# A change to a kernel

A Trainium2 kernel in raw Bass. Each change is traced through the code before it is run; then its result is given, and at the end why.

## The inputs

From the reference program:

~~~python
D_MODEL = 1024
BATCH = 1
SEQ = 512
DEPTH = 1
GRID_W = 64
NA_WIDTH = D_MODEL // 2
NA_HEADS = 8
NA_HEAD_DIM = NA_WIDTH // NA_HEADS
WIN_ROWS_MAX = 8
WIN_COLS = 16
POOL_WIDTH = D_MODEL - NA_WIDTH
POOL_WINDOWS = (2, 4, 8, 16)
POOL_GROUPS = len(POOL_WINDOWS)
POOL_GROUP_DIM = POOL_WIDTH // POOL_GROUPS
MIX_WIDTH = NA_WIDTH + POOL_WIDTH
IN_WIDTH = 3 * NA_WIDTH + POOL_WIDTH
D_FF = -(-8 * D_MODEL // (3 * 256)) * 256
EPS = 1e-6
HEAD_DIM = 64
N_HEADS = 8
N_KV_HEADS = 2
GROUP = N_HEADS // N_KV_HEADS
WINDOW = 128
BLOCK = 128
ATTN_SCALE = HEAD_DIM ** -0.5
ATTN_WIDTH = N_HEADS * HEAD_DIM
KV_WIDTH = N_KV_HEADS * HEAD_DIM
CONV_GROUPS = 8
CONV_WIDTH = CONV_GROUPS * 64
CONV_K = 3
IN_WIDTH_2 = ATTN_WIDTH + 2 * KV_WIDTH + 3 * CONV_WIDTH + 2 * D_MODEL
D_FF_2 = 2816
FFN_CONV_K = 3
NORM_EPS = 1e-5
_drawn_inputs = setup_inputs
def setup_inputs(seed=0):
    out = dict(first_inputs(seed))
    for name, value in second_inputs(seed + 1).items():
        if name != "x":
            out[name + "_2"] = value
    return out
def setup_inputs(seed=0):
    import zlib
    import numpy as np
    out = dict(_drawn_inputs(seed))
    spreads = {}
    factors = {'norm1_g': 3.579,
     'q_norm_g': 8.0,
     'k_norm_g': 8.0,
     'rpb': 5.164,
     'pool_scale': 4.05,
     'norm2_g': 3.542,
     'mix_norm_2': 3.828,
     'b_in_2': 3.375,
     'sinks_2': 64.0,
     'ffn_norm_2': 23.24,
     'final_norm_2': 7.721}
    for name, (base, spread) in spreads.items():
        noise = np.random.default_rng([zlib.crc32(name.encode()), seed]).standard_normal(out[name].shape)
        drawn = base * np.exp(spread * noise) if base else spread * noise
        out[name] = __import__('jax').numpy.asarray(drawn.astype(out[name].dtype))
    for name, factor in factors.items():
        out[name] = (out[name] * factor).astype(out[name].dtype)
    return out
~~~

## The kernel

This version passes the check below. Parts that the changes do not touch are left out, as marked.

~~~python
from contextlib import ExitStack
import concourse.bass as bass
from concourse import mybir
ALU = mybir.AluOpType
ACT = mybir.ActivationFunctionType
F32 = mybir.dt.float32
F32R = mybir.dt.float32r
AX_X = mybir.AxisListType.X
P = 128
MASKED = -1e30
def two_blocks(
    nc, x, norm1_g, w_in, q_norm_g, k_norm_g, rpb, w_pool, pool_scale, w_out, norm2_g, w_gate, w_up,
    w_down, mix_norm_2, w_in_2, b_in_2, sinks_2, conv_w_2, w_attn_branch_2, w_conv_branch_2,
    w_out_2, ffn_norm_2, w_up_2, ffn_conv_w_2, w_down_2, final_norm_2, out,
):
    T, D = x.shape[1], x.shape[2]
# ... lines 17 to 19 left out
    FC = F // P
# ... lines 21 to 23 left out
    HEADS, HD = 8, 64
    GRID = 64
    ROWS = T // GRID
    RB, CB = rpb.shape[2], rpb.shape[3]
    UNITS = 16
# ... lines 29 to 39 left out
    with ExitStack() as ctx:
        def sb(name, shape, dt=F32):
            return ctx.enter_context(nc.sbuf_tensor(name, shape, dt))
        def sem(name):
            return ctx.enter_context(nc.semaphore(name))
        ps = ctx.enter_context(nc.psum_tensor("ps", [P, 8, 512], F32))
        xT = sb("xT", [P, KC * T])
        h_hi = sb("h_hi", [P, KC * T], F32R)
        h_lo = sb("h_lo", [P, KC * T], F32R)
        g_hi = sb("g_hi", [P, KC * T], F32R)
        g_lo = sb("g_lo", [P, KC * T], F32R)
        w_stage = sb("w_stage", [P, 2, 2 * HALF])
        w_hi = sb("w_hi", [P, 2, 2 * HALF], F32R)
        w_lo = sb("w_lo", [P, 2, 2 * HALF], F32R)
        rs = sb("rs", [P, T])
        rms = sb("rms", [P, T])
        sq_sum = sb("sq_sum", [P, T])
        sq = sb("sq", [P, 2, T])
        ident = sb("ident", [P, P])
        ones = sb("ones", [P, P])
        ones_r = sb("ones_r", [P, P], F32R)
# ... lines 61 to 67 stand in the diff
        exp_sum = sb("exp_sum", [P, 2, 2])
        exp_sink = sb("exp_sink", [P, 2, 2])
        exp_all = sb("exp_all", [P, 2, 2])
        inv_sum = sb("inv_sum", [P, 2, 2])
        edge = sb("edge", [P, 2, 2, 8])
        y_sq = sb("y_sq", [P, 3, NT])
        y_bias = sb("y_bias", [P, NT])
        rms_col = sb("rms_col", [P, NT])
        rs_col = sb("rs_col", [P, NT])
        vec_rows = sb("vec_rows", [P, 3, P])
        x_sq = sb("x_sq", [P, NT])
        head_rows = sb("head_rows", [P, P], F32R)
        head_cols = sb("head_cols", [P, 32])
        qk_scale = sb("qk_scale", [P, 2])
        mid = sb("mid", [P, 14400])
# ... lines 83 to 114 left out
        PAD = 8
        U = T + 2 * PAD
        u_pad = mid[:, 12288:12288 + 2 * U].rearrange("p (b s) -> p b s", b=2)
        win = mid[:, 12288 + 2 * U:12288 + 4 * U].rearrange("p (b s) -> p b s", b=2)
        v_t = u_pad
        sq_start = mid[:, 6144:10240].rearrange("p (t d) -> p t d", t=NT)
        BR = 256
        BIAS_ROWS = [(c, 0, (ROWS - 1) * CB + 24) if c < 8 else (c, 8, (ROWS - 1) * CB + 23) for c in range(16)]
        bias_in = mid[:, 10240:10240 + HEADS * BR].rearrange("p (h s) -> p h s", h=HEADS)
        def qk_scratch(c):
            return (win[:, 0, 0:T], win[:, 1, 0:T], rms[:, :], sq_sum[:, :])[c % 4]
        qk_root = rms
        qk_parts = [g[:, 3 * T:4 * T] for g in (g_hi, g_lo)]
        sum_parts = [g[:, 7 * T:8 * T] for g in (g_hi, g_lo)]
        q2 = mid[:, 0:2048].rearrange("p (a t) -> p a t", a=4)
# ... lines 130 to 136 stand in the diff
        CZ = T + 4
        cz = mid[:, 10240:10240 + 2 * CZ].rearrange("p (b s) -> p b s", b=2)
        cy = mid[:, 11272:12296].rearrange("p (b s) -> p b s", b=2)
        cx = mid[:, 12296:13320].rearrange("p (b s) -> p b s", b=2)
        merged = mid[:, 0:4096]
        branch = mid[:, 4096:5120].rearrange("p (b s) -> p b s", b=2)
        gates = mid[:, 5120:6144].rearrange("p (b s) -> p b s", b=2)
        gain_row = mid[:, 0:D]
        y_out = mid[:, 4096:8192].rearrange("p (t d) -> p t d", t=NT)
        f_in = mid[:, 8400:8400 + 4 * CZ].rearrange("p (b s) -> p b s", b=4)
        f_cv = mid[:, 10464:10464 + 4 * T].rearrange("p (b s) -> p b s", b=4)
# ... lines 148 to 165 left out
        edge_ready = sem("edge_ready")
        mask_ready = sem("mask_ready")
# ... lines 168 to 186 left out
        qk_inverted = sem("qk_inverted")
        qk_high = sem("qk_high")
        qk_low = sem("qk_low")
        qk_spread = sem("qk_spread")
        head_rows_step = sem("head_rows_step")
        qk_ready = sem("qk_ready")
# ... lines 193 to 198 stand in the diff
        sum_ready = sem("sum_ready")
        inv_ready = sem("inv_ready")
        probs_ready = sem("probs_ready")
        probs_turned = sem("probs_turned")
        pt_ready = sem("pt_ready")
        pv_done = sem("pv_done")
        heads_hi = sem("heads_hi")
        heads_ready = sem("heads_ready")
        pads_cleared = sem("pads_cleared")
        win_step = sem("win_step")
        pool_in = sem("pool_in")
        pool_mm = sem("pool_mm")
        pool_hi = sem("pool_hi")
# ... lines 212 to 263 left out
        def beside(first, count, units):
            steps = [(n, m, k) for n in range(first, first + count) for m in range(2)
# ... lines 266 to 282 left out
        for count in (4, 4, 4, 3, 3, 3, 3, 2, 2, 2, 2, 2, 2, 0, 0, 0, 0, 0, 0):
# ... lines 284 to 299 left out
        CONV_PART = {IN2 + 3: (0, 0), IN2 + 4: (1, 0), IN2 + 5: (2, 0),
                     IN2 + 6: (1, 1), IN2 + 7: (2, 1), IN2 + 8: (0, 1)}
        def ends(part):
            return [u for u, steps in enumerate(BESIDE2) for n, m, k in steps
                    if CONV_PART[n][0] == part and k == KC - 2]
# ... lines 305 to 310 stand in the diff
            return all(u not in units for units in DVE_TURNS.values())
        def pe_turns(u):
            return sum(by_pe(v) for v in range(u))
        def unit1(u):
            return 2 * (u // 4) + u % 2, ((3, 0), (1, 2))[u // 2 % 2]
        def keys1(b):
            return (b - 1, b) if b else (0, 3)
        def unit2(u):
            return 2 * (u // 4) + u % 2, ((0, 1), (2, 3))[u // 2 % 2]
        assert (PANELS - 1) % 2 == 0
        LAST = PANELS - D // 256
        def y_bank(t, half):
            return ps[:, 4 * (1 - half) + t, :]
# ... lines 324 to 330 left out
        def rows_up(ap, dim):
            dims = [list(d) for d in ap.ap]
            offset = ap.offset + (ROWS - 1) * dims[dim][0]
            dims[dim][0] = -dims[dim][0]
            return bass.AP(ap.tensor, offset, dims)
        def inner_q(ap):
            return rows_up(ap[:, P:T].rearrange("p (b c w) -> p b w c", b=3, c=16), 2)
        def border_q(ap):
# ... lines 339 to 346 stand in the diff
            def load_x(q):
                c = slice(q * QC * P, (q + 1) * QC * P)
                sp.dma_start(x_in[:, :, c], x[0, :, c].rearrange("(t p) c -> p t c", p=P)).then_inc(x_landed[q], 16)
            def load(n, s, srcs, chunks=KC):
                for m, src in enumerate(srcs):
# ... lines 352 to 356 left out
            def cols(w, c):
                return w[:, bass.ds(c, P)]
# ... lines 359 to 381 left out
            for c, j, count in BIAS_ROWS:
                sp.dma_start(bias_in[c * ROWS:(c + 1) * ROWS, :, j:j + count],
                             bass.AP(rpb.tensor, rpb.offset + 7 - c + j,
                                     [[CB, ROWS], [RB * CB, HEADS], [1, count]])).then_inc(bias_landed, 16)
# ... lines 386 to 425 left out
        def _(pool):
            def select(ap, in_, base, pattern, mult, cmp=ALU.is_ge, fill=MASKED):
                return pool.affine_select(out=ap, in_=in_, compare_op=cmp, fill=fill, base=base,
                                          pattern=pattern, channel_multiplier=mult)
            def low_part(n, s):
                for m in range(2):
                    pool.wait_ge(w_hi_ready, 2 * n + m + 1)
                    c = slice(m * HALF, (m + 1) * HALF)
                    pool.tensor_tensor(w_lo[:, s, c], w_stage[:, s, c], low_of(w_hi[:, s, c]),
                                       ALU.subtract).then_inc(w_lo_ready, 1)
            pool.memset(ident[:, :], 0.0).then_inc(const_step, 1)
            pool.wait_ge(const_step, 1)
            select(ident[:, :], ident[:, :], 0, [[-1, P]], 1, ALU.not_equal, 1.0).then_inc(const_step, 1)
# ... lines 439 to 443 left out
            for q in range(QUARTERS):
                last = q == QUARTERS - 1
                for m in range(2):
                    pool.wait_ge(w_hi_ready if last else first_hi, m + 1 if last else 2 * q + m + 1)
                    c = first_cols(q, m)
                    pool.tensor_tensor(w_lo[:, 0, c], w_stage[:, 0, c], low_of(w_hi[:, 0, c]),
                                       ALU.subtract).then_inc(w_lo_ready if last else first_lo, 1)
            def bias_tables(h):
# ... lines 452 to 459 left out
                select(o[3], edges, -P // 2, [[0, ROWS], [0, 16]], 1).then_inc(bias_ready, 1)
# ... lines 461 to 470 left out
            for g in range(4):
                w = 1 << g
                if w < 8:
                    pool.memset(inv_edge[:, g, 0, w:8], 0.5 / w)
                pool.memset(inv_edge[:, g, 1, 0:9 - w], 0.5 / w)
                for i in range(w):
# ... lines 477 to 489 stand in the diff
                    low_part(2 * i + j, j)
            low_part(PANELS - 1, (PANELS - 1) % 2)
        @block.scalar
        def _(act):
            tile, r, src = vec_loads[0]
            act.dma_start(vec_rows[r:r + src.shape[0], tile, :], src).then_inc(norm1_landed, 16)
            def wait_apart(signal, value):
                act.wait_ge(signal, value)
                act.sem_inc(waits_passed, 1)
            def high_part(n, s, m, read=None):
# ... lines 500 to 505 left out
                act.activation(w_hi[:, s, c], w_stage[:, s, c], ACT.Copy).then_inc(w_hi_ready, 1)
# ... lines 507 to 510 left out
            def norm_chunk(r, m, par, gain):
                act.activation(chunk(h_hi, m), chunk(xT, m), ACT.Copy, scale=col(gain, m)).then_inc(x_scaled, 1)
# ... lines 513 to 522 left out
            act.activation(eps[:, 2:3], eps[:, 0:1], ACT.Copy, scale=float(HD)).then_inc(eps_ready, 1)
            act.wait_ge(norm1_ready, 1)
            def x_squares(t):
# ... lines 526 to 528 left out
                act.activation(sq_start[:, t, :], x_in[:, t, :], ACT.Square,
                               accum_out=x_sq[:, t:t + 1]).then_inc(x_squared, 1)
            for m in range(KC):
                act.wait_ge(x_ready, m + 1)
                act.activation(chunk(h_hi, m), chunk(xT, m), ACT.Copy, scale=col("norm1", m)).then_inc(x_scaled, 1)
# ... lines 534 to 537 left out
                act.activation(w_hi[:, 0, c], w_stage[:, 0, c], ACT.Copy).then_inc(w_hi_ready if last else first_hi, 1)
# ... lines 539 to 554 left out
            def root_high(half):
                act.wait_ge(qk_inverted, half + 1)
                act.activation(qk_parts[0], qk_root[:, :], ACT.Copy).then_inc(qk_high, 1)
# ... lines 558 to 560 left out
                qk_squares(c)
            ahead(1, 1)
            qk_roots(0)
            ahead(2, 0, [0])
            root_high(0)
            ahead(2, 0, [1])
# ... lines 567 to 576 stand in the diff
                    act.wait_ge(pv_done, u - 1)
                act.activation(pt[:, u % 2, :], ps[:, 6, :], ACT.Copy).then_inc(pt_ready, 1)
            for u in range(SPAN):
                if u == UNITS - 1:
                    copy_pt(u - 2, pt1)
                if u < UNITS:
                    exps(u, p1)
                if u == Q_TAKE_AT:
                    for c in (4, 6):
                        qk_squares(c)
                if u == K_TAKE_AT:
# ... lines 588 to 591 left out
                if 2 <= u < UNITS + 2 and u != UNITS - 1 and by_pe(u - 2):
                    copy_pt(u - 2, pt1)
                if u == ROOTS_AT + 1:
                    root_high(1)
                if u >= 6 and u % 4 == 2:
                    a = (u - 6) // 4
                    act.wait_ge(pv_done, 4 * a + 4)
                    act.activation(inner(chunk(g_hi, a)), inner_q(ps[:, 7, :]), ACT.Copy)
                    act.activation(border(chunk(g_hi, a)), border_q(ps[:, 7, :]), ACT.Copy).then_inc(heads_hi, 1)
# ... lines 601 to 608 left out
            def update_norm(n0, r, gain):
# ... lines 610 to 618 left out
                act.activation(sum_parts[0], sq_sum[:, :], ACT.Copy).then_inc(sum_high, 1)
            def ffn(base, r, second):
                done = FC if second else 0
                for gi, (n0, nd, f0, nf) in enumerate(ffn_plan(base)):
                    if gi == 0:
                        norm_root(r)
                    with act.Fori(0, nf // 2) as i:
                        for j in range(2):
# ... lines 627 to 632 left out
                            if second:
                                c = f0 + j + 2 * i
                                act.activation(gate, f_in[:, j, 2:2 + T], ACT.Copy,
                                               scale=col("fconv2", c)).then_inc(f_tap_act, 1)
                                wait_apart(evacuated, 2 * n + 2)
                                act.activation(up, f_in[:, 2 + j, 2:2 + T], ACT.Copy,
                                               scale=col("fconv2", c + FC)).then_inc(f_tap_act, 1)
# ... lines 640 to 642 left out
                            act.activation(chunk(g_hi, 2 * i + j), up, ACT.Copy).then_inc(f_hi, 1)
# ... lines 644 to 655 left out
            for n in range(3):
                ahead(IN2 + n, (IN2 + n) % 2)
                for m in range(2):
                    j = 2 * n + m
                    add_bias(q2[:, j, :] if j < 4 else (k2[:, 0, :] if j == 4 else v2_t), IN2 + n, m, j)
            ahead(IN2 + 3, (IN2 + 3) % 2)
            for u in range(SPAN + AFTER):
                g = UNITS + u
                if u < UNITS:
# ... lines 665 to 672 stand in the diff
                    act.activation(chunk(g_hi, a), ps[:, 7, :], ACT.Copy).then_inc(heads_hi, 1)
                for c, at in enumerate(CONV_AT):
                    if u == at[0]:
                        act.wait_ge(cz_ready, c + 1)
                        act.activation(cy[:, c % 2, :], cz[:, c % 2, 2:2 + T], ACT.Copy,
                                       scale=col("conv", 8 + c)).then_inc(tap_act, 1)
                    elif u == at[2]:
                        act.wait_ge(conv_gated, c + 1)
                        act.activation(chunk(g_hi, 4 + c), cy[:, c % 2, :], ACT.Copy).then_inc(conv_hi, 1)
                for n, m, k in BESIDE2[u]:
                    if k == KC - 2:
                        ahead(n, n % 2, [m])
                        part, half = CONV_PART[n]
# ... lines 686 to 694 left out
            def merged_high(m):
                act.wait_ge(mix_step, 3 * m + 3)
                act.activation(chunk(g_hi, m), chunk(merged, m), ACT.Copy).then_inc(merged_hi, 1)
# ... lines 698 to 712 left out
            def y_squares(part, t):
                half, c = Y_PARTS[part]
                act.wait_ge(y_part[part], t + 1)
                act.activation(y_out[:, t, y_half(half)][:, c], y_bank(t, half)[:, c], ACT.Square,
                               scale=float(D) ** -0.5, accum_out=y_sq[:, part, t:t + 1])\
                   .then_inc(y_squared[part], 1)
# ... lines 719 to 722 left out
            for t in range(NT):
# ... lines 724 to 726 left out
                act.activation(sq[:, t % 2, :], y_out[:, t, y_half(0)], ACT.Square, scale=float(D) ** -0.5,
                               accum_out=y_sq[:, 0, t:t + 1]).then_inc(y_squared[0], 1)
# ... lines 729 to 744 left out
        def _(dve):
            def take_in(n, m, par, out):
                dve.wait_ge(mm_done, 2 * n + m + 1)
                dve.tensor_tensor(out, bank(par, m), rs[:, :], ALU.mult).then_inc(evacuated, 1)
# ... lines 749 to 777 left out
            for a in range(4):
                ins = dve.memset(low_of(head_rows[32 * a:32 * a + 2, HD:P]), 1.0)
            ins.then_inc(head_rows_step, 1)
            dve.wait_ge(head_rows_step, 2)
            for a in range(4):
                dve.memset(low_of(head_rows[32 * a:32 * a + 1, HD:P]), 0.0)
                ins = dve.memset(low_of(head_rows[32 * a:32 * a + 1, 0:HD]), 1.0)
            ins.then_inc(head_rows_step, 1)
            dve.wait_ge(norm1_turned, 1)
            dve.tensor_copy(vec[:, 0:KC], ps[:, 5, 0:KC]).then_inc(norm1_ready, 1)
            def x_take(m):
                dve.wait_ge(x_turned, m + 1)
                dve.tensor_copy(chunk(xT, m), ps[:, m % 4, :]).then_inc(x_ready, 1)
# ... lines 791 to 800 left out
            for t in range(NT):
                dve.wait_ge(x_squared, t + 1)
                dve.tensor_scalar(sq_sum[:, t * P:(t + 1) * P], ident[:, :], x_sq[:, t:t + 1], None,
                                  ALU.mult).then_inc(sq_added, 1)
            norm_factor(0)
            def q_take(c):
# ... lines 807 to 810 left out
                dve.tensor_tensor(border_q(qk_chunk(c)), border(b), border(rs[:, :]),
                                  ALU.mult).then_inc(evacuated, 1)
# ... lines 813 to 817 left out
            def root_low(half):
                dve.wait_ge(qk_high, half + 1)
                dve.tensor_tensor(qk_parts[1], qk_root[:, :], low_of(qk_parts[0]), ALU.subtract).then_inc(qk_low, 1)
            def qk_norm(c):
                dve.wait_ge(qk_spread, c + 1)
                dve.scalar_tensor_tensor(qk_chunk(c), qk_chunk(c), col(QK[c][0]), qk_bank(c),
                                         ALU.mult, ALU.mult).then_inc(qk_ready, 1)
            def v_take(n, m):
                if n == 5:
                    dve.wait_ge(v_ready, m + 1)
                dve.wait_ge(mm_done, 2 * n + m + 1)
                dve.tensor_tensor(v_t[:, m, 0:T].rearrange("p (j w c) -> p j w c", j=4, c=16),
                                  by_chunk(bank(n, m)), by_chunk(rs[:, :]), ALU.mult).then_inc(evacuated, 1)
            def turn_blocks(out, in_, quarters=range(4)):
                for i in quarters:
                    for j in range(4):
                        ins = dve.transpose(
# ... lines 835 to 837 left out
            def v_turn(a, quarters=range(4)):
                dve.wait_ge(evacuated, 2 * 2 + a + 1)
                ins = turn_blocks(v1[:, :, a * P:(a + 1) * P], v_t[:, a, 0:T], quarters)
                if 3 in quarters:
                    ins.then_inc(v_ready, 1)
            def v_copy(a):
                dve.wait_ge(v_turned, a - 1)
                dve.tensor_copy(v1[:, :, a * P:(a + 1) * P],
                                v_bank(a).rearrange("p (j c) -> p j c", j=4)).then_inc(v_ready, 1)
            def normalise(u, p):
                i = u % 2
                dve.wait_ge(exp_done, 2 * u + 2)
                total = exp_sum[:, i, :]
                if u >= UNITS:
                    dve.wait_ge(sink_done, u - UNITS + 1)
                    dve.tensor_tensor(exp_all[:, i, :], total, exp_sink[:, i, :], ALU.add).then_inc(sum_ready, 1)
# ... lines 854 to 859 stand in the diff
                    ins = dve.tensor_scalar(q, q, inv_sum[:, i, b:b + 1], None, ALU.mult)
                ins.then_inc(probs_ready, 1)
            def turn_units(units, p, pt):
                u, n = units[0], len(units)
                dve.wait_ge(probs_ready, u + n)
                if u >= 2:
                    dve.wait_ge(pv_done, u)
                source = p[:, u % 2:u % 2 + n, :] if u % 4 < 2 else sq[:, u % 2:u % 2 + n, :]
                for i in range(4):
                    for j in range(4):
                        rows, cols = (t.rearrange("p b (n c) -> p (b n) c", c=P) for t in
                                      (source[32 * i:32 * i + 32, :, :], pt[32 * j:32 * j + 32, u % 2:u % 2 + n, :]))
                        ins = dve.transpose(cols[:, :, 32 * i:32 * i + 32], rows[:, :, 32 * j:32 * j + 32])
                ins.then_inc(pt_ready, n)
            def negated_scores(u, p, tables, factor, bound):
                for i, table in enumerate(tables):
                    c = slice(i * 256, (i + 1) * 256)
                    ins = dve.tensor_tensor_reduce(
# ... lines 878 to 883 stand in the diff
                k_take(c)
            v_take(2, 0)
            dve.wait_ge(vec_turned, 1)
            dve.tensor_copy(vec[:, KC:NV], ps[:, 5, KC:NV]).then_inc(vec_ready, 1)
            dve.wait_ge(vec_ready, 1)
# ... lines 889 to 896 left out
            def pool_sums(g, doublings):
# ... lines 898 to 905 left out
                for k in doublings:
# ... lines 907 to 910 left out
                    dve.tensor_tensor(win[:, k % 2, 0:n_in - d], src[:, 0:n_in - d], src[:, d:n_in],
                                      ALU.add).then_inc(win_step, 1)
            def pool_means(g):
# ... lines 914 to 920 left out
                dve.tensor_tensor(edge[:, m, :, :], ends(sums), inv_edge[:, g, :, :], ALU.mult).then_inc(win_step, 1)
                dve.wait_ge(win_step, steps_before(g) + g + 2)
                dve.tensor_tensor(ends(body), edge[:, m, :, :], ends(body), ALU.subtract).then_inc(win_step, 1)
                mid_part = slice(8, T - 8)
                dve.scalar_tensor_tensor(body[:, mid_part], sums[:, mid_part], 0.5 / w, body[:, mid_part],
                                         ALU.mult, ALU.subtract).then_inc(pool_in, 1)
            def steps_before(g):
                return sum(3 + i for i in range(g))
            for u in range(SPAN + 1):
                if u < UNITS:
                    h, bs = unit1(u)
                    dve.wait_ge(scores_done, u + 1)
                    if u >= 4:
                        dve.wait_ge(probs_turned, pe_turns(u - 3))
                        if not by_pe(u - 4):
                            dve.wait_ge(pt_ready, u - 3)
# ... lines 937 to 942 left out
                if u == min(SUMS_AT):
                    dve.memset(u_pad[:, :, 0:PAD], 0.0)
                    dve.memset(u_pad[:, :, PAD + T:U], 0.0).then_inc(pads_cleared, 1)
                    dve.wait_ge(pads_cleared, 1)
                    dve.wait_ge(edge_ready, 1)
                if u >= 7 and u % 4 == 3:
# ... lines 949 to 952 left out
                    dve.tensor_tensor(border(chunk(g_lo, a)), border_q(ps[:, 7, :]),
                                      border(low_of(chunk(g_hi, a))), ALU.subtract).then_inc(heads_ready, 1)
# ... lines 955 to 985 left out
            dve.tensor_scalar(neg_sink[:, :], sink[:, :], -1.0, None, ALU.mult).then_inc(sink_ready, 1)
            dve.wait_ge(sink_ready, 1)
            def update(n, e, par, m):
                dve.wait_ge(mm_done, 2 * n + e + 1)
                dve.tensor_tensor(chunk(xT, m), chunk(xT, m), bank(par, e), ALU.add).then_inc(evacuated, 1)
            def update_norm(n0, r, gain):
# ... lines 992 to 1000 left out
                dve.tensor_tensor(sum_parts[1], sq_sum[:, :], low_of(sum_parts[0]), ALU.subtract).then_inc(sum_low, 1)
            def ffn(base, r, second):
                done = FC if second else 0
                norm_factor(r)
                for gi, (n0, nd, f0, nf) in enumerate(ffn_plan(base)):
                    with dve.Fori(0, nf // 2) as i:
                        for j in range(2):
# ... lines 1008 to 1032 left out
                            dve.tensor_tensor(up, gate, up, ALU.mult).then_inc(f_prod, 1)
                            dve.wait_ge(f_hi, f + 1)
                            dve.tensor_tensor(chunk(g_lo, 2 * i + j), up, low_of(chunk(g_hi, 2 * i + j)),
                                              ALU.subtract).then_inc(f_ready, 1)
# ... lines 1037 to 1047 left out
            for n in range(3):
                for m in range(2):
                    j = 2 * n + m
                    take_in(IN2 + n, m, IN2 + n, q2[:, j, :] if j < 4 else (k2[:, 0, :] if j == 4 else v2_t))
            dve.wait_ge(in2_biased, 5)
            dve.tensor_copy(k2[0:HD, 1, :], k2[HD:P, 0, :])
            dve.tensor_copy(k2[HD:P, 1, :], k2[0:HD, 0, :]).then_inc(k2_ready, 1)
            dve.wait_ge(in2_biased, 6)
            turn_blocks(v2[:, :, :], v2_t[:, :]).then_inc(v_ready, 1)
            for m in range(2):
                take_in(IN2 + 3, m, IN2 + 3, cb[:, m, :])
            dve.wait_ge(pads_cleared, 2)
            dve.wait_ge(mask_ready, 1)
            def conv_stage(c, stage):
                m, y = c % 2, cy[:, c % 2, :]
                if stage == 0:
                    dve.wait_ge(in2_biased, 6 + c + 1)
                    dve.scalar_tensor_tensor(cz[:, m, 2:2 + T], cc[:, c, :], col("b_in", 10 + c), cx[:, m, :],
                                             ALU.add, ALU.mult).then_inc(cz_ready, 1)
                elif stage == 1:
                    dve.wait_ge(cz_ready, c + 1)
                    dve.wait_ge(tap_act, c + 1)
                    for tap in range(2):
                        if tap:
                            dve.wait_ge(tap_vec, 2 * c + 1)
                        dve.scalar_tensor_tensor(y, cz[:, m, 1 - tap:1 - tap + T], col("conv", 4 * (1 - tap) + c), y,
                                                 ALU.mult, ALU.add).then_inc(tap_vec, 1)
                elif stage == 2:
                    dve.wait_ge(tap_vec, 2 * c + 2)
                    dve.wait_ge(evacuated, 2 * (IN2 + (8 if c >= 2 else 3)) + m + 1)
                    dve.scalar_tensor_tensor(y, cb[:, c, :], col("b_in", 6 + c), y, ALU.add, ALU.mult)\
                       .then_inc(conv_gated, 1)
                else:
                    dve.wait_ge(conv_hi, c + 1)
                    dve.wait_ge(conv_gated, c + 1)
                    dve.tensor_tensor(chunk(g_lo, 4 + c), y, low_of(chunk(g_hi, 4 + c)), ALU.subtract)\
                       .then_inc(conv_ready, 1)
            for u in range(SPAN + AFTER):
                g = UNITS + u
                if u < UNITS:
# ... lines 1088 to 1097 stand in the diff
                    dve.tensor_tensor(chunk(g_lo, a), ps[:, 7, :], low_of(chunk(g_hi, a)), ALU.subtract)\
                       .then_inc(heads_ready, 1)
                for c, at in enumerate(CONV_AT):
                    if u in at:
                        conv_stage(c, at.index(u))
                for n, m, k in BESIDE2[u]:
                    if k == KC - 2:
                        part, half = CONV_PART[n]
                        take_in(n, m, n, (cb[:, 2 * half + m, :], cc[:, 2 * half + m, :], cx[:, m, :])[part])
# ... lines 1107 to 1113 left out
            def merge(m):
                for e in range(2):
                    dve.wait_ge(gate_done, 2 * m + e + 1)
                    dve.tensor_tensor(branch[:, e, :], branch[:, e, :], gates[:, e, :], ALU.mult).then_inc(mix_step, 1)
                dve.wait_ge(mix_step, 3 * m + 2)
                dve.tensor_tensor(chunk(merged, m), branch[:, 0, :], branch[:, 1, :], ALU.add).then_inc(mix_step, 1)
# ... lines 1120 to 1125 left out
            for e in range(2):
                dve.wait_ge(gate_done, e + 1)
                dve.wait_ge(mm_done, 2 * (MIX2 + 1) + e + 1)
                dve.tensor_tensor(branch[:, e, :], bank(MIX2 + 1, e), gates[:, e, :], ALU.mult).then_inc(evacuated, 1)
            dve.wait_ge(evacuated, 2 * (MIX2 + 1) + 2)
            dve.tensor_tensor(chunk(merged, 0), branch[:, 0, :], branch[:, 1, :], ALU.add).then_inc(mix_step, 3)
# ... lines 1132 to 1146 left out
            for i in range(4):
                for j in range(4):
                    features = xT[32 * i:32 * i + 32, 0:4 * T].rearrange("p (k t c) -> p k t c", k=4, c=P)
                    tokens = y_out[32 * j:32 * j + 32, :, y_half(0)].rearrange("p t (k c) -> p k t c", k=4)
                    ins = dve.transpose(tokens[:, :, :, 32 * i:32 * i + 32], features[:, :, :, 32 * j:32 * j + 32])
            ins.then_inc(y_turned, 1)
# ... lines 1153 to 1158 left out
            for t in range(NT):
                dve.wait_ge(y_squared[0], t + 1)
                dve.tensor_scalar(y_bias[:, t:t + 1], y_sq[:, 0, t:t + 1], eps[:, 1:2], None,
                                  ALU.add).then_inc(y_biased, 1)
                dve.tensor_tensor(y_out[:, t, y_half(0)], y_out[:, t, y_half(0)], gain_row[:, y_half(0)],
                                  ALU.mult).then_inc(y_gained, 1)
            for t in range(NT):
                dve.wait_ge(y_squared[1], t + 1)
                dve.wait_ge(y_biased, t + 1)
                dve.tensor_tensor(y_bias[:, t:t + 1], y_bias[:, t:t + 1], y_sq[:, 1, t:t + 1],
                                  ALU.add).then_inc(y_biased, 1)
            for t in range(NT):
# ... lines 1171 to 1173 left out
                dve.scalar_tensor_tensor(y_out[:, t, y_half(1)], y_bank(t, 1), rs_col[:, t:t + 1],
                                         gain_row[:, y_half(1)], ALU.mult, ALU.mult).then_inc(y_vec, 1)
        @block.tensor
        def _(pe):
            def step(par, blocks, k, operands, first, last, banks=None):
                for m in blocks:
# ... lines 1180 to 1182 left out
                    for i, (a, b) in enumerate(((wh, x_hi), (wh, x_lo), (wl, x_hi))):
                        ins = pe.matmul(bank(par if banks is None else banks, m), a, b,
# ... lines 1185 to 1218 left out
            def turn_x(m):
                if m >= 4:
                    pe.wait_ge(h_ready, m - 3)
                for t in range(NT):
                    if m % QC == 0 and t == 0:
                        pe.wait_ge(x_landed[m // QC], 16)
                    ins = pe.transpose(ps[:, m % 4, t * P:(t + 1) * P], x_in[:, t, m * P:(m + 1) * P], ident[:, :])
# ... lines 1226 to 1229 left out
            def qk_sums(half):
                for i, c in enumerate(HALF_QK * half + a for a in (0, 2, 1, 3)):
                    pe.wait_ge(qk_squared, HALF_QK * half + i + 1)
                    r = slice(32 * (c % 4), 32 * (c % 4) + 32)
                    pe.matmul(ps[r, 4, :], head_cols[:, :], qk_scratch(c), start=True, stop=True)                      .then_inc(qk_summed, 1)
            def spread(chunks):
                pe.wait_ge(qk_low, chunks[0] // HALF_QK + 1)
                for i, part in enumerate(qk_parts):
                    for c in chunks:
                        r = slice(32 * (c % 4), 32 * (c % 4) + 32)
                        ins = pe.matmul(qk_bank(c), head_rows[r, :], part[r, :], start=i == 0, stop=i == 1)
                        if i == 1:
                            ins.then_inc(qk_spread, 1)
            def turn_v(a):
                pe.wait_ge(evacuated, 2 * 5 + a % 2 + 1)
                for j in range(4):
                    ins = pe.transpose(v_bank(a)[:, j * P:(j + 1) * P], v_t[:, a % 2, j * P:(j + 1) * P], ident[:, :])
                ins.then_inc(v_turned, 1)
# ... lines 1248 to 1294 left out
            for tile, rows in enumerate(V_ROWS):
                ins = pe.transpose(ps[:, 5, at:at + rows], vec_rows[0:rows, tile, :], ident[0:rows, 0:rows])
                at += rows
            ins.then_inc(vec_turned, 1)
            qk_sums(0)
            block(2, 1)
            pe.wait_ge(vec_ready, 1)
            spread(range(HALF_QK))
            block(3, 0)
            def turn_probs(u, p):
                if not by_pe(u):
                    return
# ... lines 1307 to 1313 stand in the diff
                for i in range(2):
                    for e in range(2):
                        h, bs = unit((u + e) % UNITS)
                        r = slice(HD * e, HD * e + HD)
                        b = bs[i]
                        ins = pe.matmul(ps[:, 4 + e, i * 256:(i + 1) * 256], queries(r, h, b), keys(r, h, b),
# ... lines 1320 to 1326 stand in the diff
                bs = unit(u % UNITS)[1]
                for i, b in enumerate(bs):
                    seen = [(s, j) for s, j in enumerate(keys(b)) if j >= 0]
                    for s, j in seen:
# ... lines 1331 to 1337 stand in the diff
            def beside_unit(steps):
                for n, m, k in steps:
                    if k == 0:
                        if n == 7:
                            pe.wait_ge(v_ready, 3 + m)
# ... lines 1343 to 1345 left out
            def out1_beside(u):
                if u in OUT1_AT:
                    k = OUT1_AT[u]
                    if k < 4:
                        pe.wait_ge(heads_ready, k + 1)
# ... lines 1351 to 1357 left out
            def keys_of1(r, h, b):
                keys = by_chunk(k1[r, h // 2, :])
# ... lines 1360 to 1368 left out
            for u in range(0, SPAN + 1, 2):
                if u < UNITS:
                    if u:
                        pe.wait_ge(scores_read, u)
# ... lines 1373 to 1379 left out
                if u >= 4:
                    pe.wait_ge(v_ready, 2 if u - 4 < UNITS // 2 else 4)
# ... lines 1382 to 1387 left out
                if u == SUMS_QK_AT:
                    pe.wait_ge(scores_read, u + 2)
# ... lines 1390 to 1396 left out
                if u in SPREAD_AT:
                    pe.wait_ge(scores_read, u + 2)
# ... lines 1399 to 1415 left out
            pe.wait_ge(heads_ready, 4)
# ... lines 1417 to 1419 left out
            def ffn(base, r, done):
                for gi, (n0, nd, f0, nf) in enumerate(ffn_plan(base)):
# ... lines 1422 to 1430 left out
                    panels(nd, 2, G, range(nf), first=1)
            ffn(FFN1, 1, 0)
            panel(IN2, IN2, H, h_ready, 2 * KC)
            norm_sum(2)
            panel(IN2 + 1, IN2 + 1, H)
            panel(IN2 + 2, IN2 + 2, H)
            for m in range(2):
                open_block(IN2 + 3, m)
# ... lines 1439 to 1457 stand in the diff
                if 2 <= u < UNITS + 2:
                    turn_probs(g - 1, p2)
                beside_unit(BESIDE2[u + 1])
            def branches(n, par):
                for m in range(2):
                    if static(n):
                        pe.wait_ge((heads_ready, conv_ready)[m], (8, 4)[m])
# ... lines 1465 to 1481 left out
            def y_step(j, t, k, stop):
# ... lines 1483 to 1486 left out
                for i, (a, b) in enumerate(((x_hi, wh), (x_hi, wl), (x_lo, wh))):
                    ins = pe.matmul(o, a, b, start=j == 0 and k == 0 and i == 0, stop=stop and i == 2,
                                    skip_group_check=j == 3)
                return ins
            NF = GROUPS[-1][1]
            F_DONE = FC + GROUPS[-1][0]
            pe.wait_ge(w_lo_ready, 2 * LAST + 2)
            for k in range(NF):
# ... lines 1495 to 1499 left out
                for t in range(NT):
                    ins = y_step(0, t, k, False)
            ins.then_inc(mm_done, 2)
            for j in range(1, D // 256):
                pe.wait_ge(w_lo_ready, 2 * (LAST + j) + 2)
                for t in range(NT):
                    if j == 3:
                        pe.wait_ge(y_squared[1], t + 1)
                    for k in range(NF):
                        ins = y_step(j, t, k, j > 0 and k == NF - 1)
                    ins.then_inc(y_part[j - 1], 1)
# ... lines 1511 to 1529 left out
~~~

## The check

Each version is built for the chip and then run in the instruction-level simulator with its race detector on. The run must end, and the outputs must be finite and agree with the reference within bounds. A version can fail by a data race, a semaphore race, a deadlock, NaN or inf, wrong values, a read of memory that it has not written, or a refusal by the build. The simulator fills memory that was never written with NaN and refuses most reads of bytes that still belong to an earlier tile.

## Change 1, to the kernel above

~~~diff
--- before.py
+++ after.py
@@ -61,7 +61,7 @@
         eps = sb("eps", [P, 3])
         w_pool_sb = sb("w_pool_sb", [P, 4, P])
         inv_edge = sb("inv_edge", [P, 4, 2, 8])
-        mask2 = sb("mask2", [P, 2, 2 * P])
+        mask2 = sb("mask2", [P, 5, P])
         sink = sb("sink", [P, HEADS])
         neg_sink = sb("neg_sink", [P, HEADS])
         neg_max = sb("neg_max", [P, 2, 2])
@@ -130,7 +130,7 @@
         k2 = mid[:, 2048:3072].rearrange("p (a t) -> p a t", a=2)
         v2 = mid[:, 3072:3584].rearrange("p (n c) -> p n c", n=4)
         v2_t = mid[:, 3584:4096]
-        p2 = mid[:, 4096:5120].rearrange("p (b s) -> p b s", b=2)
+        p2 = mid[:, 4096:5120].rearrange("p (b s) -> p b s", b=4)
         pt2 = mid[:, 5120:6144].rearrange("p (b s) -> p b s", b=2)
         cb = mid[:, 6144:8192].rearrange("p (a t) -> p a t", a=4)
         cc = mid[:, 8192:10240].rearrange("p (a t) -> p a t", a=4)
@@ -193,6 +193,7 @@
         v_turned = sem("v_turned")
         v_ready = sem("v_ready")
         scores_done = sem("scores_done")
+        scores_merged = sem("scores_merged")
         scores_read = sem("scores_read")
         exp_done = sem("exp_done")
         sink_done = sem("sink_done")
@@ -305,6 +306,8 @@
         CX_END, CB_END = ends(2), [0, 0] + ends(0)
         CONV_AT = [(x + 1, x + 2, max(x + 3, y + 1), max(x + 3, y + 1) + 1) for x, y in zip(CX_END, CB_END)]
         def probs(p, u):
+            if u >= UNITS:
+                return p[:, u % 4, :]
             return p[:, u % 4, :] if u % 4 < 2 else sq[:, u % 4 - 2, :]
         DVE_TURNS = {3: (1,), 5: (2, 3)}
         def by_pe(u):
@@ -339,8 +342,9 @@
             return rows_up(ap[:, 0:P].rearrange("p (e c w) -> p w e c", e=2, c=8), 1)
         def by_chunk(ap):
             return ap.rearrange("p (w j c) -> p j w c", j=4, c=16)
-        def twice(ap):
-            return bass.AP(ap.tensor, ap.offset, [list(ap.ap[0]), [0, 2], list(ap.ap[-1])])
+        before = mask2[:, 2, :].bitcast(mybir.dt.int32)
+        def repeated(ap, count):
+            return bass.AP(ap.tensor, ap.offset, [list(ap.ap[0]), [0, count], list(ap.ap[-1])])
         block = ctx.enter_context(nc.Block())
         @block.sync
         def _(sp):
@@ -477,13 +481,13 @@
                     pool.memset(inv_edge[:, g, 0, i:i + 1], 1.0 / (w + i))
                 for i in range(9 - w, 8):
                     pool.memset(inv_edge[:, g, 1, i:i + 1], 1.0 / (w + 8 - i))
-            pool.memset(mask2[:, 0, 0:P], MASKED)
-            pool.memset(mask2[:, 0, P:2 * P], 0.0)
-            pool.memset(mask2[:, 1, :], 0.0).then_inc(edge_ready, 1)
+            pool.memset(mask2[:, 0:2, :], 0.0)
+            pool.memset(mask2[:, 2:5, :], 1.0).then_inc(edge_ready, 1)
             pool.wait_ge(edge_ready, 1)
-            select(mask2[:, 1, 0:P], mask2[:, 1, 0:P], -1, [[1, P]], -1)
-            select(mask2[:, 1, P:2 * P], mask2[:, 1, P:2 * P], 0, [[-1, P]], 1)
-            select(mask2[:, 0, P:2 * P], mask2[:, 0, P:2 * P], 0, [[-1, P]], 1).then_inc(mask_ready, 1)
+            select(mask2[:, 1, :], mask2[:, 1, :], 0, [[-1, P]], 1)
+            select(mask2[:, 2, :], mask2[:, 2, :], -1, [[1, P]], -1, fill=0.0)
+            select(mask2[:, 3, :], mask2[:, 3, :], 0, [[1, P]], -1, fill=0.0)
+            select(mask2[:, 4, :], mask2[:, 4, :], -1, [[-1, P]], 1, fill=0.0).then_inc(mask_ready, 1)
             low_part(5, 1)
             with pool.Fori(3, PANELS // 2) as i:
                 for j in range(2):
@@ -567,10 +571,17 @@
             ahead(3, 1, [0])
             def exps(u, p):
                 act.wait_ge(scores_read, u + 1)
+                width = 256 if u < UNITS else P
                 for i in range(2):
-                    q = probs(p, u)[:, i * 256:(i + 1) * 256]
+                    q = probs(p, u)[:, i * width:(i + 1) * width]
                     act.activation(q, q, ACT.Exp, scale=-1.0, bias=neg_max[:, u % 2, i:i + 1],
                                    accum_out=exp_sum[:, u % 2, i:i + 1]).then_inc(exp_done, 1)
+            def normalise(u, p):
+                act.wait_ge(inv_ready, u + 1)
+                for i in range(2):
+                    q = probs(p, u)[:, i * P:(i + 1) * P]
+                    ins = act.activation(q, q, ACT.Copy, scale=inv_sum[:, u % 2, i:i + 1])
+                ins.then_inc(probs_ready, 1)
             def copy_pt(u, pt):
                 act.wait_ge(probs_turned, pe_turns(u + 1))
                 if u >= 2:
@@ -665,8 +676,8 @@
                     exps(g, p2)
                     act.activation(exp_sink[:, g % 2, :], neg_max[:, g % 2, :], ACT.Exp,
                                    bias=sink[:, unit2(u)[0]:unit2(u)[0] + 1]).then_inc(sink_done, 1)
-                if 2 <= u < UNITS + 2:
-                    copy_pt(g - 2, pt2)
+                if 1 <= u <= UNITS:
+                    normalise(g - 1, p2)
                 if u >= 6 and u % 4 == 2:
                     a = (u - 6) // 4
                     act.wait_ge(pv_done, UNITS + 4 * a + 4)
@@ -854,6 +865,8 @@
                     dve.wait_ge(sum_ready, u - UNITS + 1)
                     total = exp_all[:, i, :]
                 dve.reciprocal(inv_sum[:, i, :], total).then_inc(inv_ready, 1)
+                if u >= UNITS:
+                    return
                 dve.wait_ge(inv_ready, u + 1)
                 for b in range(2):
                     q = probs(p, u)[:, b * 256:(b + 1) * 256]
@@ -878,6 +891,28 @@
                         out=probs(p, u)[:, c], in0=ps[:, 4 + u % 2, c], in1=table, scale=-factor,
                         scalar=bound, op0=ALU.add, op1=ALU.min, accum_out=neg_max[:, u % 2, i:i + 1])
                 ins.then_inc(scores_read, 1)
+            def merged_scores(u, bs, p, factor, bound):
+                own = ps[:, 4 + u % 2, :].rearrange("p (i s c) -> p i s c", i=2, s=2)
+                first = 1 if bs[0] == 0 else 0
+                dve.copy_predicated(own[:, first:2, 1, :], repeated(before, 2 - first),
+                                    own[:, first:2, 0, :]).then_inc(scores_merged, 1)
+                dve.wait_ge(scores_merged, u - UNITS + 1)
+                for i, b in enumerate(bs):
+                    ins = dve.tensor_tensor_reduce(
+                        out=probs(p, u)[:, i * P:(i + 1) * P], in0=own[:, i, 1, :],
+                        in1=mask2[:, int(b == 0), :], scale=-factor, scalar=bound, op0=ALU.add, op1=ALU.min,
+                        accum_out=neg_max[:, u % 2, i:i + 1])
+                ins.then_inc(scores_read, 1)
+            def split_turned(u, pt):
+                dve.wait_ge(probs_turned, pe_turns(u + 1))
+                dve.wait_ge(pv_done, u - 1)
+                turned = ps[:, 6, 0:256]
+                masks = mask2[:, 3:5, :]
+                dve.tensor_tensor(
+                    pt[:, u % 2, :].rearrange("p (s i c) -> p s i c", s=2, i=2),
+                    bass.AP(turned.tensor, turned.offset, [list(turned.ap[0]), [0, 2], [P, 2], [1, P]]),
+                    bass.AP(masks.tensor, masks.offset, [list(masks.ap[0]), [P, 2], [0, 2], [1, P]]),
+                    ALU.mult).then_inc(pt_ready, 1)
             for c in (0, 2):
                 q_take(c)
             for c in (1, 3):
@@ -1088,10 +1123,11 @@
                     h, bs = unit2(u)
                     dve.wait_ge(scores_done, g + 1)
                     dve.wait_ge(probs_turned, pe_turns(g - 3))
-                    negated_scores(g, p2, [mask2[:, int(b > 0), :] for b in bs], HD ** -0.5,
-                                   neg_sink[:, h:h + 1])
+                    merged_scores(g, bs, p2, HD ** -0.5, neg_sink[:, h:h + 1])
                 if 1 <= u <= UNITS:
                     normalise(g - 1, p2)
+                if 2 <= u < UNITS + 2:
+                    split_turned(g - 2, pt2)
                 if u >= 6 and u % 4 == 2:
                     a = (u - 6) // 4
                     dve.wait_ge(heads_hi, 4 + a + 1)
@@ -1307,7 +1343,7 @@
                 pe.wait_ge(probs_ready, u + 1)
                 if u:
                     pe.wait_ge(pt_ready, u)
-                for j in range(4):
+                for j in range(4 if u < UNITS else 2):
                     ins = pe.transpose(ps[:, 6, j * P:(j + 1) * P], probs(p, u)[:, j * P:(j + 1) * P], ident[:, :])
                 ins.then_inc(probs_turned, 1)
             def score_pair(u, unit, queries, keys):
@@ -1320,7 +1356,7 @@
                                         start=True, stop=True)
                         if i == 1:
                             ins.then_inc(scores_done, 1)
-            def value_pair(u, unit, pt, value, keys):
+            def value_pair(u, unit, pt, value, keys, steps=(2, 1)):
                 pe.wait_ge(pt_ready, u + 2)
                 if u % 4 == 0 and u:
                     pe.wait_ge(heads_ready, u // 4)
@@ -1331,7 +1367,7 @@
                         for e in range(2):
                             h = unit((u + e) % UNITS)[0]
                             ins = pe.matmul(ps[HD * e:HD * e + HD, 7, b * P:(b + 1) * P], value(h, j),
-                                            pt[:, e, (2 * i + s) * P:(2 * i + s + 1) * P],
+                                            pt[:, e, bass.ds((steps[0] * i + steps[1] * s) * P, P)],
                                             start=(s, j) == seen[0], stop=(s, j) == seen[-1])
                             if (i, s) == (1, seen[-1][0]):
                                 ins.then_inc(pv_done, 1)
@@ -1439,19 +1475,28 @@
                 for k in range(KC):
                     step((IN2 + 3) % 2, [m], k, H, k == 0, k == KC - 1)
             pe.wait_ge(k2_ready, 1)
-            def keys_of2(r, h, b):
-                keys = k2[r, 0 if h // 4 == h % 2 else 1, :]
-                return keys[:, (b - 1) * P:(b + 1) * P] if b else twice(keys[:, 0:P])
+            def score_pair2(u):
+                for i in range(2):
+                    for e in range(2):
+                        h, bs = unit2(u + e)
+                        r = slice(HD * e, HD * e + HD)
+                        b = bs[i]
+                        keys = k2[r, 0 if h // 4 == h % 2 else 1, :]
+                        c = slice(i * 256 if b else i * 256 + P, (i + 1) * 256)
+                        ins = pe.matmul(ps[:, 4 + e, c], q2[r, h // 2, b * P:(b + 1) * P],
+                                        keys[:, max(b - 1, 0) * P:(b + 1) * P], start=True, stop=True)
+                        if i == 1:
+                            ins.then_inc(scores_done, 1)
             for u in range(0, SPAN + 1, 2):
                 g = UNITS + u
                 if u < UNITS:
                     pe.wait_ge(scores_read, g)
-                    score_pair(g, unit2, lambda r, h, b: q2[r, h // 2, b * P:(b + 1) * P], keys_of2)
+                    score_pair2(u)
                 if u == 2:
                     pe.wait_ge(v_ready, 5)
                 if u >= 4:
                     value_pair(g - 4, unit2, pt2, lambda h, j: v2[:, j, h // 4 * HD:(h // 4 + 1) * HD],
-                               lambda b: (b - 1, b))
+                               lambda b: (b, b - 1), (1, 2))
                 if 2 <= u < UNITS + 2:
                     turn_probs(g - 2, p2)
                 beside_unit(BESIDE2[u])
~~~

### Trace

1. Hunks in order.
 - `mask2` grows from [P,2,256] to [P,5,128], +512 B per partition.
 - `p2` becomes four slots of 256 floats over the same `mid[4096:5120]`.
 - Semaphore `scores_merged` is new. `probs` returns `p[:, u % 4, :]` for u >= 16.
 - `twice` goes; `before` (int32 view of plane 2) and `repeated` arrive.
 - Pool fills five mask planes.
 - ACT: `exps` is 128 wide for u >= 16, and a new `normalise` replaces `copy_pt` in block 2.
 - DVE: `normalise` returns after the reciprocal; `merged_scores` (banks 4/5) and `split_turned` (bank 6 to `pt2`) are new.
 - PE: two transposes instead of four, `value_pair` gets `steps`, and `score_pair2` replaces the lambda form.

2. Mask planes. Plane 0 is 0.0. Plane 1 keeps 0 where p - c >= 0, else MASKED. Plane 2 keeps 1.0 where c - p - 1 >= 0 (c > p). Plane 3 keeps 1.0 where c >= p, plane 4 where p > c. Both memsets precede the `edge_ready` wait, and each select works in place on its own plane, so no core reads another core's partitions. DVE waits `mask_ready` before block 2.

3. Is the merge mathematically the old mask? Old: previous block where c > p, own block where c <= p, exactly 128 keys per query. `copy_predicated` puts s=0 (previous) over s=1 (own) where plane 2 is nonzero; 1.0 as int32 is nonzero. Row p then holds previous keys for c > p and own keys for c <= p. Block 0 has no previous, and `first` = 1 skips it; plane 1 masks c > p through `int(b == 0)`. -0.125 * -1e30 is large positive, and exp of its negative is 0. The same set of scores feeds max and sum.

4. Unwritten PSUM for b = 0? `score_pair2` with i=0, b=0 writes columns 128:256 with keys 0:128. Columns 0:128 are left alone. The DVE reads `own[:, 0, 1, :]` (128:256) and, in the copy, only i=1 (256:512), written by b=1 with keys 0:256. For (2,3), i=0 takes keys 128:384 into 0:256. Widths match, and every byte read is freshly written.

5. Bank order. `scores_done` at 17 comes from e=0, i=1, the last write of bank 4; the PE then writes bank 5 while the DVE is in bank 4. Different banks, so no collision. The DVE's new write into bank 4 ends before `scores_read`, since the reduce is behind `wait_ge(scores_merged, 1)`. PE waits `scores_read` >= g before the next pair. `scores_merged` goes 1..16 against waits 1..16.

6. Operand legality of `copy_predicated`: mask in SBUF, data in PSUM, fp32 output in PSUM. One PSUM tensor input is allowed and fp32 writes are allowed. The Trainium skill (VectorE and PSUM pages) does not say whether the destination counts as an input. Does `repeated(before, n)` keep int32? It rebuilds from `ap.tensor`; whether the cast lives in that handle is not printed. This remains a small risk. Shapes agree: [P,1,128] or [P,2,128] for all three.

7. Probability slots. Unit 20 rewrites slot 0, last read by the transpose of unit 16. DVE waits `pe_turns(17)`, which includes unit 16. Slots are in-place through exp and Copy; ACT `normalise` waits `inv_ready`, raised after DVE's `exp_done` wait.

8. `inv_sum` reuse: reciprocal(18) overwrites the slot that ACT normalise(16) reads. DVE iteration 3 does reciprocal(18); in iteration 2 it did `split_turned(16)`, which waited for the transpose of 16, which waited `probs_ready` 17, raised by that ACT read. Ordered. `exp_sum` and `neg_max` are rewritten for unit 18 only after DVE iteration 1 waited `exp_done` and `sink_done` of 16.

9. Mixed incrementers. `probs_ready` reaches 16 from DVE; ACT's 17 needs `inv_ready` 17, a later DVE instruction on the strict FIFO. `pt_ready`: DVE's 17 needs the transpose of unit 16, which waits `pt_ready` 16. Neither can be met by a stranger's increment.

10. Split. `turned` has keys on partitions and queries on columns, [i, c]. The output layout is (s i c): s=0 times plane 3 (query >= key, own), s=1 times plane 4 (key > query, previous). `value_pair` reads (1*i + 2*s)*P with keys (b, b-1): s=0 own, s=1 previous. Block 0 has only s=0, start and stop both set. `pv_done` fires at i=1, s=1, as b is 1 or 3. Patterns have three free dims, as `border_q` uses; one input is PSUM, the other SBUF.

11. Bank 6 and `pt2` reuse: transpose u waits `pt_ready` u, so split u-1 is over. Split u waits `pv_done` u-1, so unit u-2 was consumed. Split(16) comes after the PE's turn, itself behind all earlier PE work.

12. Deadlock? Trip u=2: PE scores 18,19, turn(16) needs ACT normalise(16) at ACT iteration 1, needing DVE reciprocal at iteration 1. Split(16) at DVE iteration 2, then turn(17) waits `pt_ready` 17. Middle, u=6: value_pair(18) waits `pt_ready` 20, given by split(19) in DVE iteration 5; turn(20) follows, split(20) follows, then heads: ACT waits `pv_done` 20, already given. PE at u=8 waits `heads_ready` 5, given in DVE iteration 6. For u=7, split(21) needs PE work of iteration 6 only, whose beside steps need no evacuation from DVE iteration 7 or later. Last: u=16 turns 30 and 31; splits fall in DVE iterations 16 and 17; PE u=18 values 30 and 31. ACT normalise(g-1) depends on DVE iteration u, on which `exps(g)` already depends. No cycle appears.

13. Space. Five 16384 B tensors, 49152 for weights, 6144 + 4096 + 1536, then `w_pool_sb` 2048, `inv_edge` 256, `mask2` 2560, small ones and rows about 2500, `mid` 57600: about 207900 B. A hidden `vec` might add about 1 KB. The limit is about 208 KiB, about 212800 B. This takes HALF as 1024; room remains.

14. Is `twice` used elsewhere? No printed line does; `keys_of1` is partly left out.

15. Forecast: no fault was found. The riskiest access is the DVE's in-PSUM predicated copy, ordered by `wait_ge(scores_done, g + 1)` and `wait_ge(scores_merged, u - UNITS + 1)`. What remains is refusal or misreading of its int32 mask or its operands. A pass is expected.

Verdict before the run: it passes the check (chance of passing: 80 in 100).

### Result

The version passed the check. It also gave the right result on a Trainium2 chip.

## Why change 1 passed

A near version failed with a data race:

~~~text
PsumBankConflict: PSUM bank conflict (core 0): DVE READ(ps) and the earlier Activation READ(ps) both use PSUM bank 6, partitions 0-31, and nothing orders them: the earlier instruction is Activation instruction #292 and engine DVE is only synchronized with Activation instructions through #287.
Prior Instruction I-2094 : ACT Activation wait:S[pv_done]>=15 out=[dt.float32@mid_set+5120:[[14400, 128], [1, 256]]] in=[dt.float32@ps_set+3072:[[4096, 128], [1, 256]], 0, 1, 0] func=ActivationFunctionType.Copy  update:S[pt_ready]++1
[cut]
~~~

From that version to this one (the hunks that bear on the fault; 12 others are left out):

~~~diff
--- before.py
+++ after.py
@@ -313,6 +310,4 @@
                 return p[:, u % 4, :]
             return p[:, u % 4, :] if u % 4 < 2 else sq[:, u % 4 - 2, :]
-        def turned(u):
-            return ps[:, 6, u % 2 * 256:u % 2 * 256 + 256]
         DVE_TURNS = {3: (1,), 5: (2, 3)}
         def by_pe(u):
@@ -579,12 +577,15 @@
                     act.activation(q, q, ACT.Exp, scale=-1.0, bias=neg_max[:, u % 2, i:i + 1],
                                    accum_out=exp_sum[:, u % 2, i:i + 1]).then_inc(exp_done, 1)
+            def normalise(u, p):
+                act.wait_ge(inv_ready, u + 1)
+                for i in range(2):
+                    q = probs(p, u)[:, i * P:(i + 1) * P]
+                    ins = act.activation(q, q, ACT.Copy, scale=inv_sum[:, u % 2, i:i + 1])
+                ins.then_inc(probs_ready, 1)
             def copy_pt(u, pt):
                 act.wait_ge(probs_turned, pe_turns(u + 1))
                 if u >= 2:
                     act.wait_ge(pv_done, u - 1)
-                if u < UNITS:
-                    act.activation(pt[:, u % 2, :], ps[:, 6, :], ACT.Copy).then_inc(pt_ready, 1)
-                else:
-                    act.activation(pt[:, u % 2, 0:256], turned(u), ACT.Copy).then_inc(pt_ready, 1)
+                act.activation(pt[:, u % 2, :], ps[:, 6, :], ACT.Copy).then_inc(pt_ready, 1)
             for u in range(SPAN):
                 if u == UNITS - 1:
@@ -676,6 +677,6 @@
                     act.activation(exp_sink[:, g % 2, :], neg_max[:, g % 2, :], ACT.Exp,
                                    bias=sink[:, unit2(u)[0]:unit2(u)[0] + 1]).then_inc(sink_done, 1)
-                if 2 <= u < UNITS + 2:
-                    copy_pt(g - 2, pt2)
+                if 1 <= u <= UNITS:
+                    normalise(g - 1, p2)
                 if u >= 6 and u % 4 == 2:
                     a = (u - 6) // 4
@@ -903,15 +904,14 @@
                         accum_out=neg_max[:, u % 2, i:i + 1])
                 ins.then_inc(scores_read, 1)
-            def before_part(u, bs, pt):
+            def split_turned(u, pt):
                 dve.wait_ge(probs_turned, pe_turns(u + 1))
-                if u >= UNITS + 2:
-                    dve.wait_ge(pv_done, u - 1)
-                first = 1 if bs[0] == 0 else 0
-                c = slice(first * P, 2 * P)
-                m = mask2[:, 3, :]
-                dve.tensor_tensor(pt[:, u % 2, 256:512][:, c].rearrange("p (i c) -> p i c", c=P),
-                                  turned(u)[:, c].rearrange("p (i c) -> p i c", c=P),
-                                  bass.AP(m.tensor, m.offset, [list(m.ap[0]), [0, 2 - first], list(m.ap[-1])]),
-                                  ALU.mult).then_inc(before_ready, 1)
+                dve.wait_ge(pv_done, u - 1)
+                turned = ps[:, 6, 0:256]
+                masks = mask2[:, 3:5, :]
+                dve.tensor_tensor(
+                    pt[:, u % 2, :].rearrange("p (s i c) -> p s i c", s=2, i=2),
+                    bass.AP(turned.tensor, turned.offset, [list(turned.ap[0]), [0, 2], [P, 2], [1, P]]),
+                    bass.AP(masks.tensor, masks.offset, [list(masks.ap[0]), [P, 2], [0, 2], [1, P]]),
+                    ALU.mult).then_inc(pt_ready, 1)
             for c in (0, 2):
                 q_take(c)
@@ -1130,5 +1128,5 @@
                     normalise(g - 1, p2)
                 if 2 <= u < UNITS + 2:
-                    before_part(g - 2, unit2(u - 2)[1], pt2)
+                    split_turned(g - 2, pt2)
                 if u >= 6 and u % 4 == 2:
                     a = (u - 6) // 4
@@ -1344,15 +1342,7 @@
                     return
                 pe.wait_ge(probs_ready, u + 1)
-                if u >= UNITS:
-                    pe.wait_ge(pt_ready, max(u - 1, UNITS))
-                    if u >= UNITS + 2:
-                        pe.wait_ge(before_ready, u - UNITS - 1)
-                    for i in range(2):
-                        ins = pe.transpose(turned(u)[:, i * P:(i + 1) * P], probs(p, u)[:, i * P:(i + 1) * P], ident[:, :])
-                    ins.then_inc(probs_turned, 1)
-                    return
                 if u:
                     pe.wait_ge(pt_ready, u)
-                for j in range(4):
+                for j in range(4 if u < UNITS else 2):
                     ins = pe.transpose(ps[:, 6, j * P:(j + 1) * P], probs(p, u)[:, j * P:(j + 1) * P], ident[:, :])
                 ins.then_inc(probs_turned, 1)
~~~

The easiest break is PSUM bank 6. In the near version both engines wait for the PE's transposes through `pe_turns(u + 1)` and then read that bank: ACT in `copy_pt` (`turned(u)`), DVE in `before_part`. Nothing orders the two reads. The message's ACT instruction waits `pv_done` >= 15, writes 256 floats at `mid` offset 5120 and reads `ps` offset 3072, which is bank 6. That makes it `copy_pt(16)`. The DVE instruction is cut; likely `before_part(16)`. The PSUM page decides it: a ScalarE read beside a VectorE read of one bank and quadrant collides, and the message applies that rule.

This version has one block-2 reader of bank 6. `copy_pt(g - 2, pt2)` is gone from the ACT loop, and `split_turned` makes both halves of `pt2` in one DVE `tensor_tensor`. ACT now scales probabilities in SBUF instead. The handover from block 1 is closed too: the transpose of unit 16 runs `pe.wait_ge(pt_ready, u)`, here 16, so ACT's copy of unit 15 has finished. DVE then waits `probs_turned`. Later transposes wait for the preceding split through the same `pt_ready`. The single product stays exact because planes 3 and 4 are complementary, matching `value_pair` with `(1, 2)` and keys `(b, b - 1)`.

The trace in hindsight. Steps 9 and 11 decided it: "which waits `pt_ready` 16" and "transpose u waits `pt_ready` u". Together they order bank 6, but the trace never names ACT and DVE as two possible readers, nor says that removing `copy_pt` leaves one; step 15 ranked the predicated copy as riskiest. The result settles what step 6 left open about legality: the copy's mask as `repeated` builds it, its PSUM source and its PSUM destination are accepted and give right values, on the chip as well. It also settles step 13's fit, which used a guessed HALF and `vec` size, and step 14's doubt whether `twice` has another use in left-out lines. Step 12's beside steps and last trips lean on unprinted `BESIDE2` and `SPAN`.

To carry over. When evacuation of a PSUM bank moves between ScalarE and VectorE, list every reader of that bank and check that a semaphore orders each cross-engine pair, reads included, and the handover from the earlier phase as well.
